# A change to a kernel

A Trainium2 kernel in raw Bass. Each change is traced through the code before it is run; then its result is given, and at the end why.

## The inputs

From the reference program:

~~~python
D_MODEL = 1024
BATCH = 1
SEQ = 256
DEPTH = 1
CHUNK = 64
N_META = 16
META_PAD = CHUNK - N_META
DN_HEADS = 4
DN_DK = 128
DN_DV = 128
DN_QK = DN_HEADS * DN_DK
DN_VW = DN_HEADS * DN_DV
SHORT_CONV = 4
CONV_CH = 512
CONV_WIDTH = 31
IN_SIZES = (DN_QK, DN_QK, DN_VW, DN_HEADS, DN_HEADS, DN_VW, 2 * CONV_CH)
IN_COLS = int(sum(IN_SIZES))
IN_SPLITS = [int(i) for i in np.cumsum(IN_SIZES)[:-1]]
N_EXPERTS = 32
TOP_K = 4
D_FF = 1024
SWIGLU_LIMIT = 7.0
SWIGLU_ALPHA = 1.702
MOE_BLOCK = 256
EPS = 1e-6
kernel_name = "hybrid_deltanet_conformer_moe_block"
_drawn_inputs = setup_inputs
def setup_inputs(seed: int = 0) -> dict:
    key = jax.random.key(seed)
    ks = jax.random.split(key, 32)
    f32 = jnp.float32
    nrm = lambda k, shape, scale: jax.random.normal(k, shape, f32) * scale
    gain = lambda k, shape: 1.0 + 0.02 * jax.random.normal(k, shape, f32)
    L = DEPTH
    dt0 = jnp.exp(jax.random.uniform(ks[5], (L, DN_HEADS), f32, np.log(1e-3), np.log(1e-1)))
    return {
        'x': nrm(ks[0], (BATCH, SEQ, D_MODEL), 1.0),
        'meta_tokens': nrm(ks[1], (N_META, D_MODEL), 1.0),
        'norm_mix_g': gain(ks[2], (L, D_MODEL)),
        'w_in': nrm(ks[3], (L, D_MODEL, IN_COLS), D_MODEL ** -0.5),
        'conv_qkv_w': nrm(ks[4], (L, SHORT_CONV, 2 * DN_QK + DN_VW), SHORT_CONV ** -0.5),
        'a_log': jnp.log(jax.random.uniform(ks[6], (L, DN_HEADS), f32, 1.0, 16.0)),
        'dt_bias': dt0 + jnp.log(-jnp.expm1(-dt0)),
        'dn_norm_g': gain(ks[7], (L, DN_DV)),
        'w_dn_out': nrm(ks[8], (L, DN_VW, D_MODEL), DN_VW ** -0.5),
        'b_glu': nrm(ks[9], (L, 2 * CONV_CH), 0.02),
        'conv_dw_w': nrm(ks[10], (L, CONV_WIDTH, CONV_CH), CONV_WIDTH ** -0.5),
        'conv_dw_b': nrm(ks[11], (L, CONV_CH), 0.02),
        'conv_ln_g': gain(ks[12], (L, CONV_CH)),
        'conv_ln_b': nrm(ks[13], (L, CONV_CH), 0.02),
        'w_conv_out': nrm(ks[14], (L, CONV_CH, D_MODEL), CONV_CH ** -0.5),
        'b_conv_out': nrm(ks[15], (L, D_MODEL), 0.02),
        'w_merge': nrm(ks[16], (L, D_MODEL, 2 * D_MODEL), D_MODEL ** -0.5),
        'b_merge': nrm(ks[17], (L, 2 * D_MODEL), 0.02),
        'w_out': nrm(ks[18], (L, D_MODEL, D_MODEL), D_MODEL ** -0.5),
        'norm_ffn_g': gain(ks[19], (L, D_MODEL)),
        'w_router': nrm(ks[20], (L, D_MODEL, N_EXPERTS), D_MODEL ** -0.5),
        'b_router': nrm(ks[21], (L, N_EXPERTS), 0.01),
        'w_gate_up': nrm(ks[22], (L, N_EXPERTS, D_MODEL, 2 * D_FF), D_MODEL ** -0.5),
        'b_gate_up': nrm(ks[23], (L, N_EXPERTS, 2 * D_FF), 0.02),
        'w_down': nrm(ks[24], (L, N_EXPERTS, D_FF, D_MODEL), D_FF ** -0.5),
        'b_down': nrm(ks[25], (L, N_EXPERTS, D_MODEL), 0.02),
        'final_norm_g': gain(ks[26], (D_MODEL,)),
    }
def setup_inputs(seed=0):
    import zlib
    import numpy as np
    out = dict(_drawn_inputs(seed))
    spreads = {}
    factors = {'dn_norm_g': 4.301,
     'b_glu': 3.033,
     'conv_ln_g': 2.762,
     'conv_ln_b': 3.141,
     'b_merge': 5.569,
     'b_router': 2.792,
     'b_gate_up': 5.457,
     'b_down': 6.285,
     'final_norm_g': 7.873,
     'b_conv_out': 6.085}
    for name, (base, spread) in spreads.items():
        noise = np.random.default_rng([zlib.crc32(name.encode()), seed]).standard_normal(out[name].shape)
        drawn = base * np.exp(spread * noise) if base else spread * noise
        out[name] = __import__('jax').numpy.asarray(drawn.astype(out[name].dtype))
    for name, factor in factors.items():
        out[name] = (out[name] * factor).astype(out[name].dtype)
    return out
~~~

## The kernel

This version passes the check below. Parts that the changes do not touch are left out, as marked.

~~~python
from contextlib import ExitStack
import numpy as np
import concourse.bass as bass
from concourse import mybir
F32 = mybir.dt.float32
I32 = mybir.dt.int32
ACT = mybir.ActivationFunctionType
ALU = mybir.AluOpType
AX = mybir.AxisListType.X
P = 128
D = 1024
KT = D // P
TOK = 256
NT = TOK // P
META = 16
SEQ = META + TOK
H = 4
HW_ = H * P
TAPS = 4
CT = 4
WIDE = 31
PAD = WIDE - 1 - META
E = 32
TOPK = 4
FT = 8
SLOTS = 64
BLOCKS = TOK // SLOTS
EPS = 1e-6
LN_EPS = 1e-5
UNITS = [(META, 0), (P, META), (P, META + P)]
C_TAP = 0
C_BGLU = C_TAP + TAPS * 3 * H
C_DWB = C_BGLU + 2 * CT
C_LNG = C_DWB + CT
C_LNB = C_LNG + CT
C_BCONV = C_LNB + CT
C_BMERGE = C_BCONV + KT
C_NMIX = C_BMERGE + 2 * KT
C_NFFN = C_NMIX + KT
C_DN = C_NFFN + KT
N_COLS = C_DN + 1
Q0, K0, V0 = 0, 4, 8
GB0, GA0, GO0, MG0 = 12, 16, 20, 24
N_PROJ = 40
PROJ_BANKS = 3
TABW = 2 * FT + 2 * NT
def build(nc, x, meta_tokens, norm_mix_g, w_in, conv_qkv_w, a_log, dt_bias, dn_norm_g, w_dn_out,
# ... lines 48 to 50 left out
    with ExitStack() as ctx:
        def sb(name, shape, dt=F32):
            return ctx.enter_context(nc.sbuf_tensor(name, shape, dt))
        def sem(name):
            return ctx.enter_context(nc.semaphore(name))
        GU = 2 * FT * P
        ring = sb("ring", [P, 2 * KT * GU + FT * D])
# ... lines 58 to 63 left out
            def take(*shape):
                n = int(np.prod(shape))
                v = area[:, at[0]:at[0] + n]
                at[0] += n
                assert at[0] <= limit
                if len(shape) == 2:
                    return v.rearrange("p (a b) -> p a b", a=shape[0])
                if len(shape) == 3:
                    return v.rearrange("p (a b c) -> p a b c", a=shape[0], b=shape[1])
                return v
# ... lines 74 to 91 left out
        setB = carve(KT * GU, 2 * KT * GU)
        gates = setB(2 * KT, TOK)
        hnT = setB(KT, SEQ)
# ... lines 95 to 97 left out
        oT = setB(H, TOK)
        yT = setB(KT, TOK)
        hn2T = setB(KT, TOK)
        bd = setB(D)
        wab = setB(KT, 2 * H)
        wr = setB(KT, E)
        nov = setB(3, P)[0:E]
        xn = gates[:, 0:8, :].rearrange("p a b -> p (a b)").rearrange("p (t d) -> p t d", t=NT)
        xmn = gates[:, 8:12, :].rearrange("p a b -> p (a b)")
        xm = gates[:, 12:16, :].rearrange("p a b -> p (a b)")
# ... lines 108 to 112 left out
        work = sb("work", [P, 7808])
# ... lines 114 to 123 left out
        moeW = carve(0, 7808)
# ... lines 125 to 127 left out
        sg = moeW(FT, SLOTS)
        hid = moeW(FT, SLOTS)
        xg = moeW(KT, SLOTS)
        y_s = moeW(512)
        og = moeW(NT, P)
        pT = moeW(2, TOK)
        oh = moeW(NT, SLOTS)
        tS_flat = tS[:, :, :, :].rearrange("p a b c -> p (a b c)")
        xg_o = tS_flat[:, 0:512].rearrange("p (k s) -> p k s", k=KT)
        y_o = gu_s[:, 0:512]
        pT_o = gu_s[:, 512:512 + TOK]
        acc = sb("acc", [P, NT, D])
        ident = sb("ident", [P, P])
        ones = sb("ones", [P, P])
        tri = sb("tri", [P, P])
        tris = sb("tris", [P, P])
        iota = sb("iota", [P, TOK])
        cols = sb("cols", [P, N_COLS])
        dwc = sb("dwc", [P, WIDE * CT])
        tab = sb("tab", [P, E, TABW])
        tabE = sb("tabE", [P, 2, TABW])
        ovi = sb("ovi", [P, 2, E], I32)
        ab = sb("ab", [P, 3, 2 * H])
        tok_s = sb("tok_s", [P, 12, 3, H])
        alog = sb("alog", [P, H])
# ... lines 153 to 157 left out
        gat = sb("gat", [P, NT, E])
        top = sb("top", [P, NT, 8])
        topi = sb("topi", [P, NT, 8], mybir.dt.uint32)
        topf = sb("topf", [P, NT, 8])
        st = sb("st", [P, 32])
        gT = hnT[0:E, 0, 0:TOK]
        eps = sb("eps", [P, 2])
        psum = ctx.enter_context(nc.psum_tensor("psum", [P, 8, 512], F32))
        pb = [psum[:, i, :] for i in range(8)]
        def heads(b, n=P, parts=P):
            return pb[b][0:parts, 0:H * n].rearrange("p (h c) -> p h c", h=H)
        s_x, s_meta, s_rows, s_small, s_bd = sem("x_in"), sem("meta_in"), sem("rows_in"), sem("small_in"), sem("bd_in")
        s_bgu, s_wab, s_wr, s_gf = sem("bgu_in"), sem("wab_in"), sem("wr_in"), sem("gf_in")
        s_mixw = [sem("mixw_in0"), sem("mixw_in1")]
        s_gu = [[sem(f"gu_in{s}_{q}") for q in range(KT // 2)] for s in range(2)]
# ... lines 173 to 179 left out
        s_proj, s_conv, s_gb, s_ga = sem("proj_done"), sem("conv_done"), sem("glu_gate"), sem("glu_out")
# ... lines 181 to 191 left out
        s_vn, s_vna, s_o, s_oa, s_su, s_sv = sem("vn"), sem("vn_ready"), sem("o"), sem("oT_ready"), sem("s_upd"), sem("state_ready")
# ... lines 193 to 195 left out
        s_ab2, s_yv, s_wo, s_wov = sem("branches_done"), sem("y_ready"), sem("out_done"), sem("h_ready")
        s_r1, s_r2, s_r3, s_r4, s_r5, s_r6 = sem("r_squares"), sem("r_meansq"), sem("r_root"), sem("r_normed"), sem("r_turned"), sem("hn2T_ready")
        s_lg, s_msk, s_ex, s_gt = sem("logits"), sem("masks_ready"), sem("r_exp"), sem("r_gates")
        s_pos, s_nov, s_ov, s_ovv, s_gtt, s_gtv, s_bm, s_bv = (sem("pos_done"), sem("nov_ready"), sem("ov_done"), sem("tables_ready"),
                                                               sem("gates_turned"), sem("gT_ready"), sem("bias_done"), sem("acc_ready"))
        m_oh, m_ga, m_pt, m_xg, m_ptc = sem("m_onehot"), sem("m_gathered"), sem("m_pt"), sem("m_xg"), sem("m_pt_copied")
        m_gu, m_ea, m_ev, m_t, m_g, m_sig, m_hid = sem("m_gu"), sem("m_gu_act"), sem("m_gu_dve"), sem("m_turned"), sem("m_gate"), sem("m_sig"), sem("m_hidden")
        m_y, m_ye, m_sc, m_add = sem("m_y"), sem("m_y_copied"), sem("m_scattered"), sem("m_added")
        o_pe, o_dve, o_act = sem("further_by_pe"), sem("further_by_dve"), sem("further_by_act")
        s_over = sem("further_blocks_over")
        m_te, m_tb, m_up, m_a = sem("m_staged"), sem("m_biased"), sem("m_up"), sem("m_product")
        s_f1, s_f3, s_f4 = sem("f_squares"), sem("f_root"), sem("f_out")
        MAIN = dict(oh=(m_oh, 4, 0), ga=(m_ga, 1, 0), pt=(m_pt, 1, 0), xg=(m_xg, 1, 0), ptc=(m_ptc, 1, 0), gu=(m_gu, 1, 0),
                    ea=(m_ea, 1, 0), ev=(m_ev, 1, 0), t=(m_t, 1, 0), tb=(m_tb, 2, 0), g=(m_g, 1, 0), up=(m_up, 1, 0),
                    a=(m_a, 1, 0), sig=(m_sig, 1, 0), hid=(m_hid, 1, 0), y=(m_y, 1, 0), ye=(m_ye, 1, 0), sc=(m_sc, 2, 0),
                    add=(m_add, 2, 0))
        PE_N, DVE_N, ACT_N = 7, 14, 4
        OVER = dict(ga=(o_pe, PE_N, 0), gu=(o_pe, PE_N, 1), t=(o_pe, PE_N, 2), pt=(o_pe, PE_N, 3), y=(o_pe, PE_N, 4),
# ... lines 214 to 216 left out
        def wait(eng, S, step, n, times=1):
            s, by_block, before = S[step]
            eng.wait_ge(s, n * by_block + (before + times))
        N_LVL = 7
        lvl_units = [[u for u in range(3) if (1 << l) < UNITS[u][0]] for l in range(N_LVL)]
        XB = {1: 3, 2: 5, 0: 7}
        YB = {1: 4, 2: 6, 0: 7}
        def small_at(u, what):
            n, _ = UNITS[u]
            b = {"x": XB, "y": YB, "yt": XB}[what][u]
            o = {"x": 0, "y": 64, "yt": 128}[what] if u == 0 else 0
            return pb[b][0:n, o:o + H * n].rearrange("p (h c) -> p h c", h=H)
        def mix_group(g):
            s = mix_w[g % 2]
            if g < 6:
                c0 = [0, HW_, 2 * HW_, 3 * HW_ + 2 * H + HW_ + 512, 3 * HW_ + 2 * H + HW_, 3 * HW_ + 2 * H][g]
                src = w_in[0][:, c0:c0 + 512].rearrange("(k p) n -> p k n", p=P)
            elif g < 10:
                src = w_merge[0][:, (g - 6) * 512:(g - 5) * 512].rearrange("(k p) n -> p k n", p=P)
            elif g < 12:
                src = (w_dn_out if g == 10 else w_conv_out)[0].rearrange("(k p) n -> p k n", p=P)
                return src, s.rearrange("p (k n) -> p k n", k=4)
            else:
                src = w_out[0][:, (g - 12) * 512:(g - 11) * 512].rearrange("(k p) n -> p k n", p=P)
            return src, s.rearrange("p (k n) -> p k n", k=KT)
        N_MIX = 14
        def wait_mixw(eng, g):
            eng.wait_ge(s_mixw[g % 2], 16 * (g // 2 + 1))
        block = ctx.enter_context(nc.Block())
        @block.sync
        def _(sp):
            def load_gate_up(e, s):
                for q in range(KT // 2):
                    dst = ring[:, (s * KT + 2 * q) * GU:(s * KT + 2 * q + 2) * GU].rearrange("p (k n) -> p k n", k=2)
                    src = w_gate_up[0][e].rearrange("(q k p) n -> q p k n", p=P, k=2)[q]
                    sp.dma_start(dst, src).then_inc(s_gu[s][q], 16)
            def load_down(e):
                for q in range(4):
                    dst = ring[:, DN0 + 2 * q * D:DN0 + 2 * (q + 1) * D].rearrange("p (k n) -> p k n", k=2)
                    src = w_down[0][e].rearrange("(q k p) n -> q p k n", p=P, k=2)[q]
                    sp.dma_start(dst, src).then_inc(s_dn[q], 16)
            sp.dma_start(acc[:, :, :], x[0].rearrange("(t p) d -> p t d", p=P)).then_inc(s_x, 16)
            sp.dma_start(xm[0:META, :], meta_tokens).then_inc(s_meta, 16)
            for g in range(2):
                src, dst = mix_group(g)
                sp.dma_start(dst, src).then_inc(s_mixw[g % 2], 16)
            sp.dma_start(bgu_rows[0:E, :], b_gate_up[0]).then_inc(s_bgu, 16)
            sp.dma_start(bd[0:E, :], b_down[0]).then_inc(s_bd, 16)
            for g in range(2, N_MIX):
                if g - 2 < 10:
                    sp.wait_ge(s_proj, 4 * (g - 1))
                else:
                    sp.wait_ge(s_ab2, KT)
                src, dst = mix_group(g)
                sp.dma_start(dst, src).then_inc(s_mixw[g % 2], 16)
                if g == 11:
                    sp.wait_ge(s_oa, 2)
                    load_gate_up(0, 0)
            sp.wait_ge(s_wo, 4)
            load_down(0)
            sp.wait_ge(s_bm, 4)
            load_gate_up(1, 1)
            def finished(e):
                sp.wait_ge(m_y, e + 1)
                more = sp.value_load(ovi[0:1, 0, bass.ds(e, 1)], min_val=0, max_val=BLOCKS - 1)
                with sp.If(more > 0):
                    before = sp.value_load(ovi[0:1, 1, bass.ds(e, 1)], min_val=0, max_val=E * BLOCKS)
                    sp.wait_ge(o_pe, (before + more) * PE_N)
                    sp.sem_inc(s_over, 1)
            finished(0)
            load_down(1)
            def load(e, s):
                load_gate_up(e, s)
                finished(e - 1)
                load_down(e)
            with sp.Fori(1, E // 2) as i:
                for s in range(2):
                    load(2 * i + s, s)
            sp.dma_start(gu_w[0][0][:, 0:D], final_norm_g.rearrange("(a d) -> a d", a=1).to_broadcast([P, D])).then_inc(s_gf, 16)
            for t in range(NT):
                sp.wait_ge(s_f4, t + 1)
                sp.dma_start(out[0][t * P:(t + 1) * P, :], acc[:, t, :]).then_inc(s_out, 16)
            sp.wait_ge(s_out, 16 * NT)
        @block.gpsimd
        def _(pool):
            steps = [0]
            def link(ins):
                steps[0] += 1
                ins.then_inc(s_pool, 1)
                pool.wait_ge(s_pool, steps[0])
            pool.memset(ones[:, :], 1.0).then_inc(s_const, 1)
            pool.memset(eps[:, 0:1], EPS).then_inc(s_const, 1)
            pool.memset(eps[:, 1:2], LN_EPS).then_inc(s_const, 1)
            pool.wait_ge(s_const, 3)
            link(pool.memset(ident[:, :], 0.0))
            pool.affine_select(out=ident[:, :], in_=ident[:, :], compare_op=ALU.not_equal, fill=1.0, base=0,
                               pattern=[[-1, P]], channel_multiplier=1).then_inc(s_const, 1)
            pool.affine_select(out=tri[:, :], in_=ones[:, :], compare_op=ALU.is_ge, fill=0.0, base=0,
                               pattern=[[1, P]], channel_multiplier=-1).then_inc(s_const, 1)
            pool.affine_select(out=tris[:, :], in_=ones[:, :], compare_op=ALU.is_gt, fill=0.0, base=0,
                               pattern=[[1, P]], channel_multiplier=-1).then_inc(s_const, 1)
            link(pool.memset(lvl[:, :, :], 0.0))
            for l in range(N_LVL):
                s = 1 << l
                nb = P // (2 * s)
                v = lvl[:, l, :].rearrange("p (b h r) -> p b h r", h=2, r=s)[:, :, 0, :]
                src = ones[:, 0:P // 2].rearrange("p (b r) -> p b r", r=s)
                link(pool.affine_select(out=v, in_=src, compare_op=ALU.is_ge, fill=0.0, base=-s,
                                        pattern=[[-2 * s, nb], [0, s]], channel_multiplier=1))
                link(pool.affine_select(out=v, in_=v, compare_op=ALU.is_ge, fill=0.0, base=2 * s - 1,
                                        pattern=[[2 * s, nb], [0, s]], channel_multiplier=-1))
            pool.iota(iota[:, :], pattern=[[1, TOK]], base=0, channel_multiplier=0,
                      allow_small_or_imprecise_dtypes=True).then_inc(s_const, 1)
        @block.scalar
        def _(sc):
            steps = [0]
            def step(ins):
                steps[0] += 1
                ins.then_inc(act, 1)
            def settle():
                sc.wait_ge(act, steps[0])
            def rows(dst, src):
                sc.dma_start(dst, src).then_inc(s_rows, 16)
# ... lines 340 to 451 left out
            for k in range(0, KT, 2):
                sc.wait_ge(s_r5, k + 1)
                nc.scalar.activation(hn2T[:, k, :], pb[k][:, 0:TOK], ACT.Copy, scale=cols[:, C_NFFN + k:C_NFFN + k + 1]).then_inc(s_r6, 1)
            for t in range(NT):
                sc.wait_ge(s_msk, t + 1)
                nc.scalar.activation(gat[:, t, :], lg[:, t, :], ACT.Exp, bias=st[:, 16 + t:17 + t]).then_inc(s_ex, 1)
            sc.wait_ge(s_gtt, 1)
            nc.scalar.activation(gT[:, :], pb[1][0:E, 0:TOK], ACT.Copy).then_inc(s_gtv, 1)
            def gu_copy(S, n):
                wait(sc, S, "gu", n)
                nc.scalar.activation(gu_s[:, 0:512], pb[0][:, :], ACT.Copy).then_inc(S["ea"][0], 1)
            def pt_copy(S, n, dst):
                wait(sc, S, "pt", n)
                nc.scalar.activation(dst, pb[5][:, 0:TOK], ACT.Copy).then_inc(S["ptc"][0], 1)
            def sigmoid(S, n):
                wait(sc, S, "g", n)
                nc.scalar.activation(sg[:, :, :], tS[:, :, 0, :], ACT.Sigmoid, scale=1.702).then_inc(S["sig"][0], 1)
            def y_copy(S, n, dst):
                wait(sc, S, "y", n)
                nc.scalar.activation(dst, pb[5][:, :], ACT.Copy).then_inc(S["ye"][0], 1)
            def expert(e, j, first, last):
                gu_copy(MAIN, e)
                sigmoid(MAIN, e)
                if not last:
                    pt_copy(MAIN, e + 1, pT[:, 1 - j, :])
                if not first:
                    sc.wait_ge(m_sc, 2 * e)
                y_copy(MAIN, e, y_s)
                more = sc.value_load(ovi[0:1, 0, bass.ds(e, 1)], min_val=0, max_val=BLOCKS - 1)
                for b in range(1, BLOCKS):
                    with sc.If(more > b - 1):
                        n = sc.value_load(ovi[0:1, 1, bass.ds(e, 1)], min_val=0, max_val=E * BLOCKS) + (b - 1)
                        gu_copy(OVER, n)
                        pt_copy(OVER, n, pT_o)
                        sigmoid(OVER, n)
                        y_copy(OVER, n, y_o)
            sc.wait_ge(s_ovv, 1)
            pt_copy(MAIN, 0, pT[:, 0, :])
            for e in (0, 1):
                expert(e, e, e == 0, False)
            with sc.Fori(1, E // 2 - 1) as i:
                for j in (0, 1):
# ... lines 494 to 502 left out
        def _(pe):
            def mm(o, l, r, a=True, z=True, **kw):
                return nc.tensor.matmul(o, l, r, start=a, stop=z, **kw)
# ... lines 506 to 519 left out
            def freed(i):
                for first, s in ((MG0, s_gate), (GO0, s_go), (GA0, s_ga), (GB0, s_gb), (0, s_conv)):
                    if i >= first:
                        pe.wait_ge(s, i - first + 1)
                        return
            def project(i):
                if i >= PROJ_BANKS:
                    freed(i - PROJ_BANKS)
                g = i // 4
                wait_mixw(pe, g)
                _, w = mix_group(g)
                c0 = META if i >= GO0 else 0
                for k in range(KT):
                    last = mm(pb[i % PROJ_BANKS][:, 0:SEQ - c0], w[:, k, (i % 4) * P:(i % 4 + 1) * P], hnT[:, k, c0:SEQ],
                              k == 0, k == KT - 1)
                last.then_inc(s_proj, 1)
            def l2_sum(i):
                if i >= 4:
                    pe.wait_ge(s_l2r, i - 3)
                mm(pb[3 + i % 4][:, 0:SEQ], ones[:, :], tmpB[:, i % H, :]).then_inc(s_l2, 1)
# ... lines 540 to 609 left out
            def fill(count):
                for _ in range(count):
                    if nxt[0] < N_PROJ:
                        project(nxt[0])
                        nxt[0] += 1
# ... lines 615 to 724 left out
            for t in range(NT):
                last = mm(pb[3][0:E, 0:P], msk[:, t, :], ones[:, :], t == 0, t == NT - 1)
            last.then_inc(s_pos, 1)
            pe.wait_ge(s_gt, 2)
            for t in range(NT):
                last = nc.tensor.transpose(pb[1][0:E, t * P:(t + 1) * P], gat[:, t, :], ident[:, :])
            last.then_inc(s_gtt, 1)
            pe.wait_ge(s_nov, 1)
            mm(pb[4][:, 0:E], nov[:, 2, :], ident[0:E, 0:E])
            mm(pb[4][:, E:2 * E], nov[:, 2, :], tris[0:E, 0:E]).then_inc(s_ov, 1)
            pe.wait_ge(s_gtv, 1)
            pe.wait_ge(s_bd, 16)
            for t in range(NT):
                for c in range(2):
                    if t == 1:
                        pe.wait_ge(s_bv, c + 1)
                    mm(pb[6 + c][:, :], gT[:, t * P:(t + 1) * P], bd[0:E, c * 512:(c + 1) * 512]).then_inc(s_bm, 1)
            def gather(S, n):
                wait(pe, S, "oh", n, 2 * NT)
                for k in range(KT):
                    for t in range(NT):
                        last = mm(pb[4][:, k * SLOTS:(k + 1) * SLOTS], hN[:, t, k * P:(k + 1) * P], oh[:, t, :], t == 0, t == NT - 1)
                last.then_inc(S["ga"][0], 1)
            def turn_pt(S, n):
                for t in range(NT):
                    last = nc.tensor.transpose(pb[5][:, t * P:(t + 1) * P], og[:, t, :], ident[:, :])
                last.then_inc(S["pt"][0], 1)
            def gate_up(S, n, j, src, arrived):
                wait(pe, S, "xg", n)
                for k in range(KT):
                    if arrived is not None and k % 2 == 0:
                        pe.wait_ge(s_gu[j][k // 2], arrived)
                    for c in range(2):
                        mm(pb[c][0:SLOTS, :], src[:, k, :], gu_w[j][k][:, c * 512:(c + 1) * 512], k == 0, k == KT - 1)
                        last = mm(pb[c][SLOTS:P, :], src[:, k, :], gu_w[j][k][:, D + c * 512:D + (c + 1) * 512], k == 0, k == KT - 1)
                last.then_inc(S["gu"][0], 1)
            def turn_gu(S, n):
                wait(pe, S, "ea", n)
                wait(pe, S, "ev", n)
                for f in range(FT):
                    last = nc.tensor.transpose(pb[2 + f // 4][:, (f % 4) * P:(f % 4 + 1) * P], gu_s[:, f * P:(f + 1) * P], ident[:, :])
                last.then_inc(S["t"][0], 1)
            def down(S, n, arrived):
                wait(pe, S, "hid", n)
                for f in range(FT):
                    if arrived is not None and f % 2 == 0:
                        pe.wait_ge(s_dn[f // 2], arrived)
                    for c in range(2):
                        last = mm(pb[5][c * SLOTS:(c + 1) * SLOTS, :], hid[:, f, :], dn_w[f][:, c * 512:(c + 1) * 512], f == 0, f == FT - 1)
                last.then_inc(S["y"][0], 1)
            def scatter(S, n, t, w, y):
                for c in range(2):
                    r = slice(c * SLOTS, (c + 1) * SLOTS)
                    last = mm(pb[6 + c][:, :], w[r, t * P:(t + 1) * P], y[r, :])
                last.then_inc(S["sc"][0], 1)
            def expert(e, i, j, first, second, last_e):
                gate_up(MAIN, e, j, xg, 16 * (i + 1))
                if not first:
                    pe.wait_ge(m_ye, e)
                    if not second:
                        pe.wait_ge(m_add, 2 * e - 2)
                    scatter(MAIN, e - 1, 0, pT[:, 1 - j, :], y_s)
                turn_gu(MAIN, e)
                if not last_e:
                    gather(MAIN, e + 1)
                if not first:
                    pe.wait_ge(m_add, 2 * e - 1)
                    scatter(MAIN, e - 1, 1, pT[:, 1 - j, :], y_s)
                if not last_e:
                    turn_pt(MAIN, e + 1)
                    pe.wait_ge(m_ptc, e + 2)
                down(MAIN, e, 16 * (e + 1))
                more = pe.value_load(ovi[0:1, 0, bass.ds(e, 1)], min_val=0, max_val=BLOCKS - 1)
                for b in range(1, BLOCKS):
                    with pe.If(more > b - 1):
                        n = pe.value_load(ovi[0:1, 1, bass.ds(e, 1)], min_val=0, max_val=E * BLOCKS) + (b - 1)
                        gather(OVER, n)
                        gate_up(OVER, n, j, xg_o, None)
                        turn_gu(OVER, n)
                        pe.wait_ge(m_ye, e + 1)
                        turn_pt(OVER, n)
                        wait(pe, OVER, "ptc", n)
                        down(OVER, n, None)
                        wait(pe, OVER, "ye", n)
                        if not first:
                            pe.wait_ge(m_add, 2 * e)
                        scatter(OVER, n, 0, pT_o, y_o)
                        wait(pe, OVER, "add", n, 1)
                        scatter(OVER, n, 1, pT_o, y_o)
                        wait(pe, OVER, "add", n, 2)
            pe.wait_ge(s_ovv, 1)
            gather(MAIN, 0)
            turn_pt(MAIN, 0)
            pe.wait_ge(m_ptc, 1)
            pe.wait_ge(s_bv, 4)
            for e in (0, 1):
                expert(e, 0, e, e == 0, e == 1, False)
            with pe.Fori(1, E // 2 - 1) as i:
# ... lines 823 to 831 left out
        def _(v):
            steps = [0]
            def step(ins):
                steps[0] += 1
                ins.then_inc(dve, 1)
            def settle():
                v.wait_ge(dve, steps[0])
            V = nc.vector
# ... lines 840 to 871 left out
            def silu(r):
                v.wait_ge(s_sgq, r + 1)
                v.wait_ge(s_conv, 4 * r + 4)
                V.tensor_tensor(qkv[:, 4 * r:4 * r + 4, :], qkv[:, 4 * r:4 * r + 4, :], tmpA, ALU.mult).then_inc(s_silu, 1)
            def l2_norm(i):
                v.wait_ge(s_l2r, i + 1)
                if i == 0:
                    v.wait_ge(s_silu, 3)
                step(V.reciprocal(tmpA[:, i % H, :], tmpA[:, i % H, :]))
                settle()
                r = qkv[:, i, :]
                if i < H:
                    V.scalar_tensor_tensor(out=r, in0=r, scalar=float(P) ** -0.5, in1=tmpA[:, i % H, :], op0=ALU.mult, op1=ALU.mult).then_inc(s_qkn, 1)
                else:
                    V.tensor_tensor(r, r, tmpA[:, i % H, :], ALU.mult).then_inc(s_qkn, 1)
# ... lines 887 to 968 left out
            def go(i):
                v.wait_ge(s_gosig, i + 1)
                V.tensor_tensor(sgo[:, i, :], pb[(GO0 + i) % PROJ_BANKS][:, 0:TOK], scr2[:, i, :], ALU.mult).then_inc(s_go, 1)
# ... lines 972 to 1120 left out
            v.wait_ge(s_pos, 2)
            for t in range(NT):
                step(V.scalar_tensor_tensor(out=lg2[:, t, :], in0=pb[2][:, t * E:(t + 1) * E], scalar=1.0, in1=msk[:, t, :], op0=ALU.add, op1=ALU.mult))
            for b in range(1, BLOCKS):
                step(V.tensor_scalar(nov[:, b - 1, :], pb[3][0:E, 0:P], float(SLOTS * b), None, ALU.is_gt))
            settle()
            for t in range(NT):
                step(V.tensor_scalar(tab[:, :, 2 * FT + t], lg2[:, t, :], -1.0, None, ALU.add))
            step(V.tensor_tensor(nov[:, 0, :], nov[:, 0, :], nov[:, 1, :], ALU.add))
            settle()
            V.tensor_tensor(nov[:, 2, :], nov[:, 0, :], nov[:, 2, :], ALU.add).then_inc(s_nov, 1)
            v.wait_ge(s_ov, 1)
            V.tensor_copy(ovi[:, :, :], pb[4][:, 0:2 * E].rearrange("p (a e) -> p a e", a=2)).then_inc(s_ovv, 1)
            v.wait_ge(s_tab, 2)
            for t in range(NT):
                for c in range(2):
                    v.wait_ge(s_bm, 2 * t + c + 1)
                    a = acc[:, t, c * 512:(c + 1) * 512]
                    V.tensor_tensor(a, a, pb[6 + c], ALU.add).then_inc(s_bv, 1)
            v.wait_ge(s_bv, 4)
            gain = cols[:, C_NFFN:C_NFFN + KT].unsqueeze(2).to_broadcast([P, KT, SLOTS])
            def stage(e, n, j):
                V.tensor_copy(tabE[:, j, :], tab[:, bass.ds(e, 1), :].rearrange("p a b -> p (a b)")).then_inc(m_te, 1)
                v.wait_ge(m_te, n + 1)
            def onehots(S, b, j):
                row = iota[:, b * SLOTS:(b + 1) * SLOTS]
                for t in range(NT):
                    slot = tabE[:, j, 2 * FT + t:2 * FT + t + 1]
                    gate = tabE[:, j, 2 * FT + NT + t:2 * FT + NT + t + 1]
                    V.tensor_scalar(oh[:, t, :], row, slot, None, ALU.is_equal).then_inc(S["oh"][0], 1)
                    V.tensor_scalar(og[:, t, :].rearrange("p (a s) -> p a s", a=2), row.unsqueeze(1).to_broadcast([P, 2, SLOTS]),
                                    slot, gate, ALU.is_equal, ALU.mult).then_inc(S["oh"][0], 1)
            def xg_copy(S, n, dst):
                wait(v, S, "ga", n)
                V.tensor_tensor(dst, pb[4].rearrange("p (k s) -> p k s", k=KT), gain, ALU.mult).then_inc(S["xg"][0], 1)
            def gu_copy(S, n):
                wait(v, S, "gu", n)
                V.tensor_copy(gu_s[:, 512:1024], pb[1]).then_inc(S["ev"][0], 1)
            def bias_clip(S, n, j):
                wait(v, S, "t", n)
                bias = tabE[:, j, 0:2 * FT].rearrange("p (f g) -> p f g", g=2)
                for b in range(2):
                    f = slice(b * FT // 2, (b + 1) * FT // 2)
                    V.tensor_tensor(tS[:, f, :, :], pb[2 + b].rearrange("p (f g s) -> p f g s", f=FT // 2, g=2),
                                    bias[:, f, :].unsqueeze(3).to_broadcast([P, FT // 2, 2, SLOTS]), ALU.add).then_inc(S["tb"][0], 1)
                wait(v, S, "tb", n, 2)
                V.tensor_scalar(tS[:, :, 0, :], tS[:, :, 0, :], 7.0, None, ALU.min).then_inc(S["g"][0], 1)
                V.tensor_scalar(tS[:, :, 1, :], tS[:, :, 1, :], 7.0, -7.0, ALU.min, ALU.max).then_inc(S["up"][0], 1)
            def swiglu(S, n):
                wait(v, S, "up", n)
                V.scalar_tensor_tensor(out=hid[:, :, :], in0=tS[:, :, 1, :], scalar=1.0, in1=tS[:, :, 0, :],
                                       op0=ALU.add, op1=ALU.mult).then_inc(S["a"][0], 1)
                wait(v, S, "a", n)
                wait(v, S, "sig", n)
                V.tensor_tensor(hid[:, :, :], hid[:, :, :], sg[:, :, :], ALU.mult).then_inc(S["hid"][0], 1)
            def add(S, n, t):
                wait(v, S, "sc", n, t + 1)
                a = acc[:, t, :].rearrange("p (c d) -> p c d", c=2)
                V.tensor_tensor(a, a, psum[:, 6:8, :], ALU.add).then_inc(S["add"][0], 1)
            def expert(e, j, first, last):
                if not last:
                    stage(e + 1, e + 1, 1 - j)
                    v.wait_ge(m_pt, e + 1)
                    onehots(MAIN, 0, 1 - j)
                gu_copy(MAIN, e)
                if not first:
                    add(MAIN, e - 1, 0)
                bias_clip(MAIN, e, j)
                if not last:
                    xg_copy(MAIN, e + 1, xg)
                swiglu(MAIN, e)
                if not first:
                    add(MAIN, e - 1, 1)
                    v.wait_ge(m_add, 2 * e)
                more = v.value_load(ovi[0:1, 0, bass.ds(e, 1)], min_val=0, max_val=BLOCKS - 1)
                for b in range(1, BLOCKS):
                    with v.If(more > b - 1):
                        n = v.value_load(ovi[0:1, 1, bass.ds(e, 1)], min_val=0, max_val=E * BLOCKS) + (b - 1)
                        v.wait_ge(m_y, e + 1)
                        onehots(OVER, b, j)
                        xg_copy(OVER, n, xg_o)
                        gu_copy(OVER, n)
                        bias_clip(OVER, n, j)
                        swiglu(OVER, n)
                        for t in range(NT):
                            add(OVER, n, t)
                        wait(v, OVER, "add", n, 2)
                        v.sem_inc(s_over, 1)
            stage(0, 0, 0)
            onehots(MAIN, 0, 0)
            xg_copy(MAIN, 0, xg)
            for e in (0, 1):
                expert(e, e, e == 0, False)
            with v.Fori(1, E // 2 - 1) as i:
                for j in (0, 1):
# ... lines 1216 to 1228 left out
_INS = ['x', 'meta_tokens', 'norm_mix_g', 'w_in', 'conv_qkv_w', 'a_log', 'dt_bias', 'dn_norm_g', 'w_dn_out',
# ... lines 1230 to 1232 left out
_OUT = (1, 256, 1024)
def kernel(**inputs):
# ... lines 1235 to 1240 left out
    for name in _INS:
        a = _np.ascontiguousarray(inputs[name])
        arrays[f"in_{name}"] = a
        args.append(nc.dram_tensor(f"in_{name}", a.shape, _mybir.dt.from_np(a.dtype), kind="ExternalInput").ap())
    args.append(nc.dram_tensor("out_0", _OUT, _mybir.dt.float32, kind="ExternalOutput").ap())
# ... lines 1246 to 1249 left out
~~~

## The check

Each version is built for the chip and then run in the instruction-level simulator with its race detector on. The run must end, and the outputs must be finite and agree with the reference within bounds. A version can fail by a data race, a semaphore race, a deadlock, NaN or inf, wrong values, a read of memory that it has not written, or a refusal by the build. The simulator fills memory that was never written with NaN and refuses most reads of bytes that still belong to an earlier tile.

## Change 1, to the kernel above

~~~diff
--- before.py
+++ after.py
@@ -98,10 +98,8 @@
         oT = setB(H, TOK)
         yT = setB(KT, TOK)
         hn2T = setB(KT, TOK)
-        bd = setB(D)
         wab = setB(KT, 2 * H)
         wr = setB(KT, E)
-        nov = setB(3, P)[0:E]
         xn = gates[:, 0:8, :].rearrange("p a b -> p (a b)").rearrange("p (t d) -> p t d", t=NT)
         xmn = gates[:, 8:12, :].rearrange("p a b -> p (a b)")
         xm = gates[:, 12:16, :].rearrange("p a b -> p (a b)")
@@ -129,9 +127,14 @@
         hid = moeW(FT, SLOTS)
         xg = moeW(KT, SLOTS)
         y_s = moeW(512)
+        hid_o = moeW(FT, SLOTS)
         og = moeW(NT, P)
         pT = moeW(2, TOK)
         oh = moeW(NT, SLOTS)
+        hid_end = NT * D + 2 * FT * SLOTS + 2 * FT * SLOTS + 3 * FT * SLOTS
+        bd = work[:, hid_end:hid_end + D]
+        nov = sg[:, :, :].rearrange("p a b -> p (a b)")[0:E, 0:3 * P].rearrange("p (a c) -> p a c", a=3)
+        gT = hid[:, :, :].rearrange("p a b -> p (a b)")[0:E, 0:TOK]
         tS_flat = tS[:, :, :, :].rearrange("p a b c -> p (a b c)")
         xg_o = tS_flat[:, 0:512].rearrange("p (k s) -> p k s", k=KT)
         y_o = gu_s[:, 0:512]
@@ -146,7 +149,7 @@
         dwc = sb("dwc", [P, WIDE * CT])
         tab = sb("tab", [P, E, TABW])
         tabE = sb("tabE", [P, 2, TABW])
-        ovi = sb("ovi", [P, 2, E], I32)
+        ovi = sb("ovi", [P, 3, E], I32)
         ab = sb("ab", [P, 3, 2 * H])
         tok_s = sb("tok_s", [P, 12, 3, H])
         alog = sb("alog", [P, H])
@@ -160,7 +163,6 @@
         topi = sb("topi", [P, NT, 8], mybir.dt.uint32)
         topf = sb("topf", [P, NT, 8])
         st = sb("st", [P, 32])
-        gT = hnT[0:E, 0, 0:TOK]
         eps = sb("eps", [P, 2])
         psum = ctx.enter_context(nc.psum_tensor("psum", [P, 8, 512], F32))
         pb = [psum[:, i, :] for i in range(8)]
@@ -205,7 +207,7 @@
         s_over = sem("further_blocks_over")
         m_te, m_tb, m_up, m_a = sem("m_staged"), sem("m_biased"), sem("m_up"), sem("m_product")
         s_f1, s_f3, s_f4 = sem("f_squares"), sem("f_root"), sem("f_out")
-        MAIN = dict(oh=(m_oh, 4, 0), ga=(m_ga, 1, 0), pt=(m_pt, 1, 0), xg=(m_xg, 1, 0), ptc=(m_ptc, 1, 0), gu=(m_gu, 1, 0),
+        MAIN = dict(oh=(m_oh, 4, 0), ga=(m_ga, 1, 0), pt=(m_pt, 1, 0), xg=(m_xg, 1, 0), ptc=(m_ptc, 1, 0), gu=(m_gu, KT // 2, KT // 2 - 1),
                     ea=(m_ea, 1, 0), ev=(m_ev, 1, 0), t=(m_t, 1, 0), tb=(m_tb, 2, 0), g=(m_g, 1, 0), up=(m_up, 1, 0),
                     a=(m_a, 1, 0), sig=(m_sig, 1, 0), hid=(m_hid, 1, 0), y=(m_y, 1, 0), ye=(m_ye, 1, 0), sc=(m_sc, 2, 0),
                     add=(m_add, 2, 0))
@@ -245,11 +247,10 @@
         block = ctx.enter_context(nc.Block())
         @block.sync
         def _(sp):
-            def load_gate_up(e, s):
-                for q in range(KT // 2):
-                    dst = ring[:, (s * KT + 2 * q) * GU:(s * KT + 2 * q + 2) * GU].rearrange("p (k n) -> p k n", k=2)
-                    src = w_gate_up[0][e].rearrange("(q k p) n -> q p k n", p=P, k=2)[q]
-                    sp.dma_start(dst, src).then_inc(s_gu[s][q], 16)
+            def load_gate_up(e, s, q):
+                dst = ring[:, (s * KT + 2 * q) * GU:(s * KT + 2 * q + 2) * GU].rearrange("p (k n) -> p k n", k=2)
+                src = w_gate_up[0][e].rearrange("(q k p) n -> q p k n", p=P, k=2)[q]
+                sp.dma_start(dst, src).then_inc(s_gu[s][q], 16)
             def load_down(e):
                 for q in range(4):
                     dst = ring[:, DN0 + 2 * q * D:DN0 + 2 * (q + 1) * D].rearrange("p (k n) -> p k n", k=2)
@@ -261,37 +262,47 @@
                 src, dst = mix_group(g)
                 sp.dma_start(dst, src).then_inc(s_mixw[g % 2], 16)
             sp.dma_start(bgu_rows[0:E, :], b_gate_up[0]).then_inc(s_bgu, 16)
-            sp.dma_start(bd[0:E, :], b_down[0]).then_inc(s_bd, 16)
-            for g in range(2, N_MIX):
-                if g - 2 < 10:
-                    sp.wait_ge(s_proj, 4 * (g - 1))
-                else:
-                    sp.wait_ge(s_ab2, KT)
+            for g in range(2, 12):
+                sp.wait_ge(s_proj, 4 * (g - 1))
                 src, dst = mix_group(g)
                 sp.dma_start(dst, src).then_inc(s_mixw[g % 2], 16)
-                if g == 11:
-                    sp.wait_ge(s_oa, 2)
-                    load_gate_up(0, 0)
+            sp.wait_ge(s_oa, 2)
+            sp.dma_start(bd[0:E, :], b_down[0]).then_inc(s_bd, 16)
+            for q in (0, 1):
+                load_gate_up(0, 0, q)
+            for g in (12, 13):
+                sp.wait_ge(s_ab2, KT)
+                src, dst = mix_group(g)
+                sp.dma_start(dst, src).then_inc(s_mixw[g % 2], 16)
+            for q in (2, 3):
+                load_gate_up(0, 0, q)
+            sp.wait_ge(s_yv, KT)
+            load_gate_up(1, 1, 0)
             sp.wait_ge(s_wo, 4)
+            load_gate_up(1, 1, 1)
+            load_gate_up(1, 1, 2)
             load_down(0)
-            sp.wait_ge(s_bm, 4)
-            load_gate_up(1, 1)
-            def finished(e):
-                sp.wait_ge(m_y, e + 1)
+            sp.wait_ge(s_lg, NT)
+            load_gate_up(1, 1, 3)
+            def load_next(e, s):
+                sp.wait_ge(m_gu, (KT // 2) * e + 1)
+                sp.sem_inc(s_over, 1)
                 more = sp.value_load(ovi[0:1, 0, bass.ds(e, 1)], min_val=0, max_val=BLOCKS - 1)
                 with sp.If(more > 0):
-                    before = sp.value_load(ovi[0:1, 1, bass.ds(e, 1)], min_val=0, max_val=E * BLOCKS)
-                    sp.wait_ge(o_pe, (before + more) * PE_N)
+                    last = sp.value_load(ovi[0:1, 2, bass.ds(e, 1)], min_val=0, max_val=E * BLOCKS)
+                    wait(sp, OVER, "gu", last)
                     sp.sem_inc(s_over, 1)
-            finished(0)
-            load_down(1)
-            def load(e, s):
-                load_gate_up(e, s)
-                finished(e - 1)
-                load_down(e)
-            with sp.Fori(1, E // 2) as i:
+                for q in range(KT // 2):
+                    sp.wait_ge(m_gu, (KT // 2) * e + (q + 1))
+                    sp.sem_inc(s_over, 1)
+                    load_gate_up(e + 2, s, q)
+                sp.wait_ge(m_y, e + 1)
+                load_down(e + 1)
+            with sp.Fori(0, E // 2 - 1) as i:
                 for s in range(2):
-                    load(2 * i + s, s)
+                    load_next(2 * i + s, s)
+            sp.wait_ge(m_y, E - 1)
+            load_down(E - 1)
             sp.dma_start(gu_w[0][0][:, 0:D], final_norm_g.rearrange("(a d) -> a d", a=1).to_broadcast([P, D])).then_inc(s_gf, 16)
             for t in range(NT):
                 sp.wait_ge(s_f4, t + 1)
@@ -455,8 +466,6 @@
             for t in range(NT):
                 sc.wait_ge(s_msk, t + 1)
                 nc.scalar.activation(gat[:, t, :], lg[:, t, :], ACT.Exp, bias=st[:, 16 + t:17 + t]).then_inc(s_ex, 1)
-            sc.wait_ge(s_gtt, 1)
-            nc.scalar.activation(gT[:, :], pb[1][0:E, 0:TOK], ACT.Copy).then_inc(s_gtv, 1)
             def gu_copy(S, n):
                 wait(sc, S, "gu", n)
                 nc.scalar.activation(gu_s[:, 0:512], pb[0][:, :], ACT.Copy).then_inc(S["ea"][0], 1)
@@ -474,9 +483,6 @@
                 sigmoid(MAIN, e)
                 if not last:
                     pt_copy(MAIN, e + 1, pT[:, 1 - j, :])
-                if not first:
-                    sc.wait_ge(m_sc, 2 * e)
-                y_copy(MAIN, e, y_s)
                 more = sc.value_load(ovi[0:1, 0, bass.ds(e, 1)], min_val=0, max_val=BLOCKS - 1)
                 for b in range(1, BLOCKS):
                     with sc.If(more > b - 1):
@@ -485,8 +491,15 @@
                         pt_copy(OVER, n, pT_o)
                         sigmoid(OVER, n)
                         y_copy(OVER, n, y_o)
-            sc.wait_ge(s_ovv, 1)
+                if first:
+                    sc.wait_ge(s_bm, 4)
+                else:
+                    sc.wait_ge(m_sc, 2 * e)
+                y_copy(MAIN, e, y_s)
             pt_copy(MAIN, 0, pT[:, 0, :])
+            sc.wait_ge(s_gtt, 1)
+            nc.scalar.activation(gT[:, :], pb[1][0:E, 0:TOK], ACT.Copy).then_inc(s_gtv, 1)
+            sc.wait_ge(s_ovv, 2)
             for e in (0, 1):
                 expert(e, e, e == 0, False)
             with sc.Fori(1, E // 2 - 1) as i:
@@ -725,20 +738,6 @@
             for t in range(NT):
                 last = mm(pb[3][0:E, 0:P], msk[:, t, :], ones[:, :], t == 0, t == NT - 1)
             last.then_inc(s_pos, 1)
-            pe.wait_ge(s_gt, 2)
-            for t in range(NT):
-                last = nc.tensor.transpose(pb[1][0:E, t * P:(t + 1) * P], gat[:, t, :], ident[:, :])
-            last.then_inc(s_gtt, 1)
-            pe.wait_ge(s_nov, 1)
-            mm(pb[4][:, 0:E], nov[:, 2, :], ident[0:E, 0:E])
-            mm(pb[4][:, E:2 * E], nov[:, 2, :], tris[0:E, 0:E]).then_inc(s_ov, 1)
-            pe.wait_ge(s_gtv, 1)
-            pe.wait_ge(s_bd, 16)
-            for t in range(NT):
-                for c in range(2):
-                    if t == 1:
-                        pe.wait_ge(s_bv, c + 1)
-                    mm(pb[6 + c][:, :], gT[:, t * P:(t + 1) * P], bd[0:E, c * 512:(c + 1) * 512]).then_inc(s_bm, 1)
             def gather(S, n):
                 wait(pe, S, "oh", n, 2 * NT)
                 for k in range(KT):
@@ -757,17 +756,18 @@
                     for c in range(2):
                         mm(pb[c][0:SLOTS, :], src[:, k, :], gu_w[j][k][:, c * 512:(c + 1) * 512], k == 0, k == KT - 1)
                         last = mm(pb[c][SLOTS:P, :], src[:, k, :], gu_w[j][k][:, D + c * 512:D + (c + 1) * 512], k == 0, k == KT - 1)
-                last.then_inc(S["gu"][0], 1)
+                    if S is MAIN and k % 2 or k == KT - 1:
+                        last.then_inc(S["gu"][0], 1)
             def turn_gu(S, n):
                 wait(pe, S, "ea", n)
                 wait(pe, S, "ev", n)
                 for f in range(FT):
                     last = nc.tensor.transpose(pb[2 + f // 4][:, (f % 4) * P:(f % 4 + 1) * P], gu_s[:, f * P:(f + 1) * P], ident[:, :])
                 last.then_inc(S["t"][0], 1)
-            def down(S, n, arrived):
+            def down(S, n, hid, arrived):
                 wait(pe, S, "hid", n)
                 for f in range(FT):
-                    if arrived is not None and f % 2 == 0:
+                    if f % 2 == 0:
                         pe.wait_ge(s_dn[f // 2], arrived)
                     for c in range(2):
                         last = mm(pb[5][c * SLOTS:(c + 1) * SLOTS, :], hid[:, f, :], dn_w[f][:, c * 512:(c + 1) * 512], f == 0, f == FT - 1)
@@ -777,11 +777,23 @@
                     r = slice(c * SLOTS, (c + 1) * SLOTS)
                     last = mm(pb[6 + c][:, :], w[r, t * P:(t + 1) * P], y[r, :])
                 last.then_inc(S["sc"][0], 1)
+            def output_biases():
+                pe.wait_ge(s_ovv, 2)
+                pe.wait_ge(s_bd, 16)
+                for t in range(NT):
+                    for c in range(2):
+                        if t == 1:
+                            pe.wait_ge(s_bv, c + 1)
+                        mm(pb[6 + c][:, :], gT[:, t * P:(t + 1) * P], bd[0:E, c * 512:(c + 1) * 512]).then_inc(s_bm, 1)
             def expert(e, i, j, first, second, last_e):
                 gate_up(MAIN, e, j, xg, 16 * (i + 1))
-                if not first:
+                if first:
+                    output_biases()
+                else:
                     pe.wait_ge(m_ye, e)
-                    if not second:
+                    if second:
+                        pe.wait_ge(s_bv, 4)
+                    else:
                         pe.wait_ge(m_add, 2 * e - 2)
                     scatter(MAIN, e - 1, 0, pT[:, 1 - j, :], y_s)
                 turn_gu(MAIN, e)
@@ -793,7 +805,6 @@
                 if not last_e:
                     turn_pt(MAIN, e + 1)
                     pe.wait_ge(m_ptc, e + 2)
-                down(MAIN, e, 16 * (e + 1))
                 more = pe.value_load(ovi[0:1, 0, bass.ds(e, 1)], min_val=0, max_val=BLOCKS - 1)
                 for b in range(1, BLOCKS):
                     with pe.If(more > b - 1):
@@ -801,22 +812,30 @@
                         gather(OVER, n)
                         gate_up(OVER, n, j, xg_o, None)
                         turn_gu(OVER, n)
-                        pe.wait_ge(m_ye, e + 1)
                         turn_pt(OVER, n)
                         wait(pe, OVER, "ptc", n)
-                        down(OVER, n, None)
+                        down(OVER, n, hid_o, 16 * (e + 1))
                         wait(pe, OVER, "ye", n)
-                        if not first:
+                        if first:
+                            pe.wait_ge(s_bv, 4)
+                        else:
                             pe.wait_ge(m_add, 2 * e)
                         scatter(OVER, n, 0, pT_o, y_o)
                         wait(pe, OVER, "add", n, 1)
                         scatter(OVER, n, 1, pT_o, y_o)
                         wait(pe, OVER, "add", n, 2)
-            pe.wait_ge(s_ovv, 1)
+                down(MAIN, e, hid, 16 * (e + 1))
             gather(MAIN, 0)
             turn_pt(MAIN, 0)
+            for t in range(NT):
+                last = nc.tensor.transpose(pb[1][0:E, t * P:(t + 1) * P], gat[:, t, :], ident[:, :])
+            last.then_inc(s_gtt, 1)
+            pe.wait_ge(s_nov, 1)
+            mm(pb[6][:, 0:E], nov[:, 2, :], ident[0:E, 0:E])
+            mm(pb[6][:, E:2 * E], nov[:, 2, :], tris[0:E, 0:E])
+            mm(pb[6][:, 2 * E:3 * E], nov[:, 2, :], tri[0:E, 0:E]).then_inc(s_ov, 1)
+            pe.wait_ge(s_gtv, 1)
             pe.wait_ge(m_ptc, 1)
-            pe.wait_ge(s_bv, 4)
             for e in (0, 1):
                 expert(e, 0, e, e == 0, e == 1, False)
             with pe.Fori(1, E // 2 - 1) as i:
@@ -1121,23 +1140,11 @@
             v.wait_ge(s_pos, 2)
             for t in range(NT):
                 step(V.scalar_tensor_tensor(out=lg2[:, t, :], in0=pb[2][:, t * E:(t + 1) * E], scalar=1.0, in1=msk[:, t, :], op0=ALU.add, op1=ALU.mult))
-            for b in range(1, BLOCKS):
-                step(V.tensor_scalar(nov[:, b - 1, :], pb[3][0:E, 0:P], float(SLOTS * b), None, ALU.is_gt))
             settle()
             for t in range(NT):
                 step(V.tensor_scalar(tab[:, :, 2 * FT + t], lg2[:, t, :], -1.0, None, ALU.add))
-            step(V.tensor_tensor(nov[:, 0, :], nov[:, 0, :], nov[:, 1, :], ALU.add))
-            settle()
-            V.tensor_tensor(nov[:, 2, :], nov[:, 0, :], nov[:, 2, :], ALU.add).then_inc(s_nov, 1)
-            v.wait_ge(s_ov, 1)
-            V.tensor_copy(ovi[:, :, :], pb[4][:, 0:2 * E].rearrange("p (a e) -> p a e", a=2)).then_inc(s_ovv, 1)
+            settle()
             v.wait_ge(s_tab, 2)
-            for t in range(NT):
-                for c in range(2):
-                    v.wait_ge(s_bm, 2 * t + c + 1)
-                    a = acc[:, t, c * 512:(c + 1) * 512]
-                    V.tensor_tensor(a, a, pb[6 + c], ALU.add).then_inc(s_bv, 1)
-            v.wait_ge(s_bv, 4)
             gain = cols[:, C_NFFN:C_NFFN + KT].unsqueeze(2).to_broadcast([P, KT, SLOTS])
             def stage(e, n, j):
                 V.tensor_copy(tabE[:, j, :], tab[:, bass.ds(e, 1), :].rearrange("p a b -> p (a b)")).then_inc(m_te, 1)
@@ -1166,7 +1173,7 @@
                 wait(v, S, "tb", n, 2)
                 V.tensor_scalar(tS[:, :, 0, :], tS[:, :, 0, :], 7.0, None, ALU.min).then_inc(S["g"][0], 1)
                 V.tensor_scalar(tS[:, :, 1, :], tS[:, :, 1, :], 7.0, -7.0, ALU.min, ALU.max).then_inc(S["up"][0], 1)
-            def swiglu(S, n):
+            def swiglu(S, n, hid):
                 wait(v, S, "up", n)
                 V.scalar_tensor_tensor(out=hid[:, :, :], in0=tS[:, :, 1, :], scalar=1.0, in1=tS[:, :, 0, :],
                                        op0=ALU.add, op1=ALU.mult).then_inc(S["a"][0], 1)
@@ -1177,18 +1184,27 @@
                 wait(v, S, "sc", n, t + 1)
                 a = acc[:, t, :].rearrange("p (c d) -> p c d", c=2)
                 V.tensor_tensor(a, a, psum[:, 6:8, :], ALU.add).then_inc(S["add"][0], 1)
+            def add_output_biases():
+                for t in range(NT):
+                    for c in range(2):
+                        v.wait_ge(s_bm, 2 * t + c + 1)
+                        a = acc[:, t, c * 512:(c + 1) * 512]
+                        V.tensor_tensor(a, a, pb[6 + c], ALU.add).then_inc(s_bv, 1)
+                v.wait_ge(s_bv, 4)
             def expert(e, j, first, last):
                 if not last:
                     stage(e + 1, e + 1, 1 - j)
                     v.wait_ge(m_pt, e + 1)
                     onehots(MAIN, 0, 1 - j)
                 gu_copy(MAIN, e)
-                if not first:
+                if first:
+                    add_output_biases()
+                else:
                     add(MAIN, e - 1, 0)
                 bias_clip(MAIN, e, j)
                 if not last:
                     xg_copy(MAIN, e + 1, xg)
-                swiglu(MAIN, e)
+                swiglu(MAIN, e, hid)
                 if not first:
                     add(MAIN, e - 1, 1)
                     v.wait_ge(m_add, 2 * e)
@@ -1196,19 +1212,30 @@
                 for b in range(1, BLOCKS):
                     with v.If(more > b - 1):
                         n = v.value_load(ovi[0:1, 1, bass.ds(e, 1)], min_val=0, max_val=E * BLOCKS) + (b - 1)
-                        v.wait_ge(m_y, e + 1)
+                        v.wait_ge(m_pt, e + (1 if last else 2))
+                        wait(v, MAIN, "hid", e)
                         onehots(OVER, b, j)
                         xg_copy(OVER, n, xg_o)
                         gu_copy(OVER, n)
                         bias_clip(OVER, n, j)
-                        swiglu(OVER, n)
+                        swiglu(OVER, n, hid_o)
                         for t in range(NT):
                             add(OVER, n, t)
                         wait(v, OVER, "add", n, 2)
                         v.sem_inc(s_over, 1)
             stage(0, 0, 0)
             onehots(MAIN, 0, 0)
+            for b in range(1, BLOCKS):
+                step(V.tensor_scalar(nov[:, b - 1, :], pb[3][0:E, 0:P], float(SLOTS * b), None, ALU.is_gt))
+            settle()
+            step(V.tensor_tensor(nov[:, 0, :], nov[:, 0, :], nov[:, 1, :], ALU.add))
+            settle()
+            V.tensor_tensor(nov[:, 2, :], nov[:, 0, :], nov[:, 2, :], ALU.add).then_inc(s_nov, 1)
             xg_copy(MAIN, 0, xg)
+            v.wait_ge(s_ov, 1)
+            V.tensor_copy(ovi[:, 0:2, :], pb[6][:, 0:2 * E].rearrange("p (a e) -> p a e", a=2)).then_inc(s_ovv, 1)
+            V.tensor_scalar(ovi[:, 2, :], pb[6][:, 2 * E:3 * E], 1.0, 0.0, ALU.subtract, ALU.max).then_inc(s_ovv, 1)
+            v.wait_ge(s_ovv, 2)
             for e in (0, 1):
                 expert(e, e, e == 0, False)
             with v.Fori(1, E // 2 - 1) as i:
~~~

### Trace

1. Hunks in order.
 - `bd` and `nov` leave setB. `bd` goes to `work[hid_end:]`, `nov` into `sg`, `gT` into `hid`; `hid_o` is new.
 - `ovi` gains a third row.
 - `m_gu` counts 4 per expert.
 - SP: `load_gate_up` is split by q and issued earlier; `finished` becomes `load_next`.
 - ACT: the `gT` copy moves after the first `pt_copy`; the MAIN `y_copy` goes after the further blocks.
 - PE: the table matmuls move after `gather(MAIN, 0)` and use pb[6]; the bias matmuls move into expert 0; `down(MAIN)` goes last.
 - DVE: the `nov` and `ovi` work moves after `onehots(MAIN, 0, 0)`; the bias adds move into expert 0; further blocks use `hid_o`.

2. Layout. `hid_end` = 2048 + 1024 + 1024 + 1536 = 5632. If the partly hidden first carves are hN, gu_s and tS (4096 words together), then sg is 4096–4608, hid 4608–5120, xg 5120–5632, y_s 5632–6144, hid_o 6144–6656, og to 6912, pT to 7424 and oh to 7552, below 7808. So `bd` covers exactly y_s and hid_o. The first y_s write waits on `sc.wait_ge(s_bm, 4)`; hid_o is first written after `add_output_biases`, which waits for all four `s_bm`. `gT` sits in hid, first overwritten by `swiglu(MAIN, 0, hid)` after those same waits. `nov` (384 of 512 words) is read before `s_ov`, while the first sigmoid follows ACT's wait on `s_ovv` 2. These overlays close. Which earlier view of `work` the `bd` DMA meets after `s_oa` 2 is in left-out lines.

3. Early ring loads. Each q covers 2 × 2048 = 4096 words. For set 1, q 0 is exactly `gates` (16 × 256), loaded after `s_yv` reaches KT. q 1 and 2 follow `s_wo` 4; q 3 follows `s_lg` NT. Whether hn2T begins at or above word 12288 of setB depends on three left-out carves, so that is not decided here. The set 0 loads before the loop come no earlier than before.

4. Does `m_gu` count correctly? For MAIN the condition holds at k = 1, 3, 5, 7: four increments per expert. `wait(S, "gu", n)` asks 4n + 3 + 1, which is 4, 8, and 128 for n = 0, 1, 31. OVER increments only at k = 7. `load_next(e)` with q = 0 asks 4e + 1, after k = 0 and 1 are done. Matmuls complete in program order, so chunk q is free for MAIN.

5. Do further blocks still hold that chunk? `tri` is inclusive, so row 2 of `ovi` is the inclusive count minus 1, clamped at 0: the index of the last further block. `wait(sp, OVER, "gu", last)` asks 7·last + 2. The PE order ga, gu, t, pt, y, sc, sc gives gate_up the second increment. That protects the weights, given a correct `last`.

6. Who writes `ovi` before SP reads it? The writes are DVE's, after `xg_copy(MAIN, 0, xg)`: `v.wait_ge(s_ov, 1)`, then the two instructions that increment `s_ovv`. ACT waits `s_ovv` 2, PE waits it in `output_biases`, DVE waits it itself. SP has no wait on `s_ovv`. Its first read, at i = 0, s = 0, is:
 `sp.wait_ge(m_gu, (KT // 2) * e + 1)` → `m_gu` ≥ 1,
 `sp.sem_inc(s_over, 1)`,
 `more = sp.value_load(ovi[0:1, 0, bass.ds(e, 1)] ...)`.

7. Does `m_gu` ≥ 1 imply that `ovi` was written? The increment hangs on the k = 1 matmul of `gate_up(MAIN, 0, ...)`. Before it, PE has waited `m_oh` 4, `s_nov` 1, `s_gtv` 1, `m_ptc` 1, `m_xg` 1 and `s_gu[0][0]` 16. `m_xg` 1 comes from the DVE instruction directly before the `s_ov` wait, so it does not cover the `ovi` writes. `s_gtv` comes from ACT, whose wait there is `s_gtt`; ACT's `s_ovv` wait comes later. `s_nov` is earlier on DVE. PE's own `s_ovv` wait sits in `output_biases()`, called after `gate_up` returns, hence after all four `m_gu` increments.

8. Could another SP wait supply the order? Before the loop SP waits `s_proj`, `s_oa`, `s_ab2`, `s_yv`, `s_wo` and `s_lg`, all from earlier phases. `s_over` is only incremented; no printed line waits on it. The replaced code read `ovi` after `m_y` ≥ 1, which follows PE's `s_ovv` wait; the move to `m_gu` drops that chain. So the DVE write of `ovi[:, 0:2, :]` and the SP read of `ovi[0, 0, 0]` are unordered. The eight matmuls of k = 0 and 1 may make the write land first in time, but no semaphore says so. The overview page of the Trainium skill states that engines run in parallel and synchronise only through semaphores. For e = 1, `m_gu` ≥ 5 follows PE's `s_ovv` wait, so only the first trip is open; there the row-2 load, if taken, is open as well.

9. Remaining PSUM. The `ovi` products use pb[6] columns 0–96; both DVE reads finish before `output_biases` writes pb[6], by `s_ovv` 2. pb[1] holds turned gates until `s_gtv`, awaited before `gate_up` writes it. pb[5] is copied (`m_ptc`) before further blocks, and each block waits its "ye" before `down(MAIN)`. These close. The `s_gt` wait dropped before turning `gat` leans on `m_oh` 4 from later DVE work; the intervening lines are left out.

10. Deadlock in the new order? In a further block DVE waits `m_pt` e + 2 (32 for the last expert) and its own `m_hid`; PE reaches turn_pt(e + 1) first. `down(OVER)` needs `s_dn` at 16(e + 1), issued by the preceding trip after `m_y` ≥ e; for e = 0 it is already issued. ACT's final `y_copy` follows the further blocks, and no block waits on `m_ye`. SP covers e = 0..29, then `load_down(31)` after `m_y` ≥ 31, matching PE. `gu_w[0][0]` is free for the final gain, since expert 30's `down` follows its further blocks. No cycle appears.

11. Weighing. The unordered `ovi` read in the first trip is present on every schedule and met at expert 0, ahead of anything numerical. The left-out carves are only open questions. What remains doubtful is whether the detector follows a sequencer load of a table word; if it does, a data race on `ovi` is the forecast.

Verdict before the run: it fails with a data race (chance of passing: 24 in 100).

### Result

The version failed with a data race.

~~~text
RaceCondition: Single-core race (core 0)
READ(ovi) without proper synchronization with prior op WRITE(ovi) which is DVE instruction #459, but this READ is only synchronized with DVE instructions through #458.
Prior Instruction I-6204 : DVE TensorCopy wait:S[ov_done]>=1 out=[dt.int32@ovi_set:[[96, 128], [1, 64]]] in=[dt.float32@psum_set+3072:[[4096, 128], [1, 64]]]  update:S[tables_ready]++1
Current Instruction I-114 :  SP TensorLoad out=[R[SP_tmp_load_ovi_111]] in=[dt.int32@ovi_set:R[SP_tmp_112][[96, 1], [1, 1]], dt.int32@ovi_set:R[SP_tpb_base_hi][[96, 1], [1, 1]]] 
~~~

## Trying a fix

Step 8 found this fault. I-6204, DVE instruction #459, is the copy into `ovi[:, 0:2, :]` with `tables_ready` (`s_ovv`); SP's load I-114 is ordered only through #458. Waiting for `s_ovv` 2 in `load_next` covers that row and row 2.

~~~diff
--- before.py
+++ after.py
@@ -286,4 +286,5 @@
             load_gate_up(1, 1, 3)
             def load_next(e, s):
+                sp.wait_ge(s_ovv, 2)
                 sp.wait_ge(m_gu, (KT // 2) * e + 1)
                 sp.sem_inc(s_over, 1)
~~~

Both `ovi` writes increment `s_ovv`, so count 2 orders all three rows before either SP load. Nothing increments it further. The tables need no weights from the loop, and the loads for experts 0 and 1 are issued before it, so no cycle arises. PE, ACT and DVE already wait for 2. The risk is a second fault behind the first, such as an overlay in left-out carves or a slip in the further blocks. Chance of passing: 82 in 100.

The patched version passed the check.

The run confirms that the added `sp.wait_ge(s_ovv, 2)` closes the race and that no second fault showed in the check; the patched version was not run on a chip. It cures the fault and gives up no part of the change. Only the first trip needs the wait; the later ones repeat it. The forecast's "the loads for experts 0 and 1 are issued before it" is false for `load_down(1)`, which the first trip issues.

## Why change 1 failed

The message reports the fault, and the Trainium skill's overview page gives the rule: engines run in parallel and are ordered with each other only by semaphores. In the earlier passing kernel `m_y` protected the read, since PE waited `s_ovv` before any expert.

On a chip the hazard is real: a stale zero would skip the wait for further blocks and let SP overwrite weights still in use.

The trace in hindsight. The forecast before the first run was right, and steps 6 to 8 decided it; they hold.

Step 1's "issued earlier" is false for expert 0's loads into set 0, before the loop: q 0 and 1 still follow `s_oa` 2, and q 2 and 3 now come after mix groups 12 and 13. Step 2 assumed which views fill the first 4096 words. Step 3's "three left-out carves" is a guess: three lines are hidden. Step 9 left the dropped `s_gt` wait to unseen lines. The patched version passed with these unchanged, so the simulator found no fault in them. The doubt in step 11, whether the detector follows a sequencer load, is settled by the TensorLoad in the message.

To carry over. When a queue's wait moves from a late semaphore to an earlier one, list the accesses that the late one ordered transitively before the queue's later work, and check that some chain of waits, on whatever path, still orders each of them before the first access that conflicts with it.
